# SSM front: u-block stores and adaLN product scaling moved from the GpSimd queue to ScalarE, with earlier partial-sum loading in the scan

A Trainium2 kernel in raw Bass, reviewed for correctness before it was run.

## The reference

~~~python
import math
import jax, jax.numpy as jnp
from jax import lax
import numpy as np
D_MODEL = 1024
BATCH = 1
SEQ = 4096
DEPTH = 2
N_MIXERS = 2
N_SSM_LAYERS = (DEPTH + 1) // 2
N_CONV_LAYERS = DEPTH // 2
SSM_WIDTH = D_MODEL
SSM_GROUP = 16
SSM_GROUPS = SSM_WIDTH // SSM_GROUP
SSM_STATE = 64
SSM_CHUNK = 128
DT_MIN = 0.001
DT_MAX = 0.1
CONV_WIDTH = D_MODEL
CONV_K = 3
N_GROUPS = 4
EXPERTS_PER_GROUP = 8
N_EXPERTS = N_GROUPS * EXPERTS_PER_GROUP
TOP_K = 2
D_EXPERT = D_MODEL // 2
RMS_EPS = 1e-6
kernel_name = 'hybrid_s5_shortconv_hier_moe'
def rmsnorm(x, g):
    x32 = x.astype(jnp.float32)
    y = x32 * lax.rsqrt(jnp.mean(x32 * x32, axis=-1, keepdims=True) + RMS_EPS)
    return (y * g.astype(jnp.float32)).astype(x.dtype)
def modulate(h, shift, scale):
    return h * (1 + scale[:, None, :]) + shift[:, None, :]
def _complex_affine_combine(e1, e2):
    a1r, a1i, b1r, b1i = e1
    a2r, a2i, b2r, b2i = e2
    return (a2r * a1r - a2i * a1i,
            a2r * a1i + a2i * a1r,
            a2r * b1r - a2i * b1i + b2r,
            a2r * b1i + a2i * b1r + b2i)
def s5_mixer(h, w_in, lam_re, lam_im, log_dt, b_re, b_im, c_re, c_im, d_skip, w_glu):
    f32 = jnp.float32
    bsz, seq, _ = h.shape
    u = (h @ w_in).astype(f32)
    lr, li = lam_re.astype(f32), lam_im.astype(f32)
    dt = jnp.exp(log_dt.astype(f32))[:, None]
    mag = jnp.exp(lr * dt)
    ab_re = mag * jnp.cos(li * dt)
    ab_im = mag * jnp.sin(li * dt)
    den = lr * lr + li * li
    cf_re = ((ab_re - 1) * lr + ab_im * li) / den
    cf_im = (ab_im * lr - (ab_re - 1) * li) / den
    br, bi = b_re.astype(f32), b_im.astype(f32)
    bb_re = cf_re[..., None] * br - cf_im[..., None] * bi
    bb_im = cf_re[..., None] * bi + cf_im[..., None] * br
    cr, ci = c_re.astype(f32), c_im.astype(f32)
    n_chunks = seq // SSM_CHUNK
    uc = u.reshape(bsz, n_chunks, SSM_CHUNK, SSM_GROUPS, SSM_GROUP).transpose(1, 0, 2, 3, 4)
    blk_shape = (bsz, SSM_CHUNK, SSM_GROUPS, SSM_STATE)
    a_re = jnp.broadcast_to(ab_re, blk_shape)
    a_im = jnp.broadcast_to(ab_im, blk_shape)
    def chunk_step(carry, u_blk):
        h_re, h_im = carry
        bu_re = jnp.einsum('btgk,gpk->btgp', u_blk, bb_re)
        bu_im = jnp.einsum('btgk,gpk->btgp', u_blk, bb_im)
        A_re, A_im, S_re, S_im = lax.associative_scan(
            _complex_affine_combine, (a_re, a_im, bu_re, bu_im), axis=1)
        st_re = S_re + A_re * h_re[:, None] - A_im * h_im[:, None]
        st_im = S_im + A_re * h_im[:, None] + A_im * h_re[:, None]
        y = (jnp.einsum('btgp,gkp->btgk', st_re, cr)
             - jnp.einsum('btgp,gkp->btgk', st_im, ci))
        return (st_re[:, -1], st_im[:, -1]), y
    h0 = jnp.zeros((bsz, SSM_GROUPS, SSM_STATE), f32)
    _, ys = lax.scan(chunk_step, (h0, h0), uc)
    y = ys.transpose(1, 0, 2, 3, 4).reshape(bsz, seq, SSM_WIDTH) + d_skip.astype(f32) * u
    y = jax.nn.gelu(y).astype(h.dtype)
    val, gate = jnp.split(y @ w_glu, 2, axis=-1)
    return val * jax.nn.sigmoid(gate)
def short_conv_mixer(h, w_in, conv_w, w_out):
    b_g, c_g, v = jnp.split(h @ w_in, 3, axis=-1)
    u = c_g * v
    z = lax.conv_general_dilated(
        u, conv_w[:, None, :].astype(u.dtype), window_strides=(1,),
        padding=[(CONV_K - 1, 0)], dimension_numbers=('NWC', 'WIO', 'NWC'),
        feature_group_count=CONV_WIDTH)
    return (b_g * z) @ w_out
def hier_moe(h, wg, bg, we, be, w1, w3, w2):
    f32 = jnp.float32
    bsz, seq, d = h.shape
    T = bsz * seq
    hf = h.reshape(T, d)
    g_prob = jax.nn.softmax((hf @ wg).astype(f32) + bg.astype(f32), axis=-1)
    gp, gi = lax.top_k(g_prob, 1)
    e_logits = ((hf @ we).astype(f32) + be.astype(f32)).reshape(T, N_GROUPS, EXPERTS_PER_GROUP)
    e_sel = jnp.take_along_axis(e_logits, gi[:, :, None], axis=1)[:, 0]
    ev, ei = lax.top_k(e_sel, TOP_K)
    wts = gp * jax.nn.softmax(ev, axis=-1)
    eid = gi * EXPERTS_PER_GROUP + ei
    flat_e = eid.reshape(-1)
    order = jnp.argsort(flat_e)
    tok = order // TOP_K
    sizes = jnp.bincount(flat_e, length=N_EXPERTS).astype(jnp.int32)
    xs = hf[tok]
    a = lax.ragged_dot(xs, w1, sizes)
    b = lax.ragged_dot(xs, w3, sizes)
    o = lax.ragged_dot(jax.nn.silu(a) * b, w2, sizes)
    o = o * wts.reshape(-1)[order][:, None].astype(o.dtype)
    y = jnp.zeros_like(hf).at[tok].add(o)
    return y.reshape(bsz, seq, d)
def setup_inputs(seed: int = 0) -> dict:
    f32 = jnp.float32
    key = jax.random.key(seed)
    ks = jax.random.split(key, 32)
    def nrm(k, shape, scale):
        return jax.random.normal(k, shape, f32) * scale
    n_idx = jnp.arange(SSM_STATE, dtype=f32)
    ssm_shape = (N_SSM_LAYERS, SSM_GROUPS, SSM_STATE)
    return {
        'x': nrm(ks[0], (BATCH, SEQ, D_MODEL), 1.0),
        'c': nrm(ks[1], (BATCH, D_MODEL), 1.0),
        'ada_w': nrm(ks[2], (DEPTH, D_MODEL, 6 * D_MODEL), 0.1 * D_MODEL ** -0.5),
        'ada_b': nrm(ks[3], (DEPTH, 6 * D_MODEL), 0.02),
        'norm1_g': 1.0 + nrm(ks[4], (DEPTH, D_MODEL), 0.02),
        'norm2_g': 1.0 + nrm(ks[5], (DEPTH, D_MODEL), 0.02),
        'ssm_w_in': nrm(ks[6], (N_SSM_LAYERS, D_MODEL, SSM_WIDTH), D_MODEL ** -0.5),
        'ssm_lam_re': -0.5 + nrm(ks[7], ssm_shape, 0.01),
        'ssm_lam_im': math.pi * n_idx + nrm(ks[8], ssm_shape, 0.01),
        'ssm_log_dt': jax.random.uniform(ks[9], (N_SSM_LAYERS, SSM_GROUPS), f32,
                                         math.log(DT_MIN), math.log(DT_MAX)),
        'ssm_b_re': nrm(ks[10], (N_SSM_LAYERS, SSM_GROUPS, SSM_STATE, SSM_GROUP), (2 * SSM_GROUP) ** -0.5),
        'ssm_b_im': nrm(ks[11], (N_SSM_LAYERS, SSM_GROUPS, SSM_STATE, SSM_GROUP), (2 * SSM_GROUP) ** -0.5),
        'ssm_c_re': nrm(ks[12], (N_SSM_LAYERS, SSM_GROUPS, SSM_GROUP, SSM_STATE), SSM_STATE ** -0.5),
        'ssm_c_im': nrm(ks[13], (N_SSM_LAYERS, SSM_GROUPS, SSM_GROUP, SSM_STATE), SSM_STATE ** -0.5),
        'ssm_d': nrm(ks[14], (N_SSM_LAYERS, SSM_WIDTH), 1.0),
        'ssm_w_glu': nrm(ks[15], (N_SSM_LAYERS, SSM_WIDTH, 2 * D_MODEL), SSM_WIDTH ** -0.5),
        'conv_w_in': nrm(ks[16], (N_CONV_LAYERS, D_MODEL, 3 * CONV_WIDTH), D_MODEL ** -0.5),
        'conv_w': nrm(ks[17], (N_CONV_LAYERS, CONV_K, CONV_WIDTH), CONV_K ** -0.5),
        'conv_w_out': nrm(ks[18], (N_CONV_LAYERS, CONV_WIDTH, D_MODEL), CONV_WIDTH ** -0.5),
        'moe_wg': nrm(ks[19], (DEPTH, D_MODEL, N_GROUPS), D_MODEL ** -0.5),
        'moe_bg': nrm(ks[20], (DEPTH, N_GROUPS), 0.01),
        'moe_we': nrm(ks[21], (DEPTH, D_MODEL, N_EXPERTS), D_MODEL ** -0.5),
        'moe_be': nrm(ks[22], (DEPTH, N_EXPERTS), 0.01),
        'moe_w1': nrm(ks[23], (DEPTH, N_EXPERTS, D_MODEL, D_EXPERT), D_MODEL ** -0.5),
        'moe_w3': nrm(ks[24], (DEPTH, N_EXPERTS, D_MODEL, D_EXPERT), D_MODEL ** -0.5),
        'moe_w2': nrm(ks[25], (DEPTH, N_EXPERTS, D_EXPERT, D_MODEL), D_EXPERT ** -0.5),
        'final_g': 1.0 + nrm(ks[26], (D_MODEL,), 0.02),
    }
def reference(x, c, ada_w, ada_b, norm1_g, norm2_g,
              ssm_w_in, ssm_lam_re, ssm_lam_im, ssm_log_dt, ssm_b_re, ssm_b_im,
              ssm_c_re, ssm_c_im, ssm_d, ssm_w_glu,
              conv_w_in, conv_w, conv_w_out,
              moe_wg, moe_bg, moe_we, moe_be, moe_w1, moe_w3, moe_w2, final_g):
    cond = jax.nn.silu(c)
    for i in range(DEPTH):
        mod = cond @ ada_w[i] + ada_b[i]
        sh1, sc1, g1, sh2, sc2, g2 = jnp.split(mod, 6, axis=-1)
        hn = modulate(rmsnorm(x, norm1_g[i]), sh1, sc1)
        j = i // N_MIXERS
        if i % N_MIXERS == 0:
            out = s5_mixer(hn, ssm_w_in[j], ssm_lam_re[j], ssm_lam_im[j], ssm_log_dt[j],
                           ssm_b_re[j], ssm_b_im[j], ssm_c_re[j], ssm_c_im[j],
                           ssm_d[j], ssm_w_glu[j])
        else:
            out = short_conv_mixer(hn, conv_w_in[j], conv_w[j], conv_w_out[j])
        x = x + (1 + g1)[:, None, :] * out
        hn = modulate(rmsnorm(x, norm2_g[i]), sh2, sc2)
        x = x + (1 + g2)[:, None, :] * hier_moe(hn, moe_wg[i], moe_bg[i], moe_we[i], moe_be[i],
                                                moe_w1[i], moe_w3[i], moe_w2[i])
    return rmsnorm(x, final_g)
_drawn_inputs = setup_inputs
def setup_inputs(seed=0):
    import zlib
    import numpy as np
    out = dict(_drawn_inputs(seed))
    spreads = {}
    factors = {}
    for name, (base, spread) in spreads.items():
        noise = np.random.default_rng([zlib.crc32(name.encode()), seed]).standard_normal(out[name].shape)
        drawn = base * np.exp(spread * noise) if base else spread * noise
        out[name] = __import__('jax').numpy.asarray(drawn.astype(out[name].dtype))
    for name, factor in factors.items():
        out[name] = (out[name] * factor).astype(out[name].dtype)
    return out
~~~

## The kernel before

This version passed the check below.

Parts that the change does not touch are left out, as marked.

~~~python
from contextlib import ExitStack
import numpy as np
import concourse.bass as bass
from concourse import mybir
F32 = mybir.dt.float32
F32R = mybir.dt.float32r
I32 = mybir.dt.int32
ALU = mybir.AluOpType
ACT = mybir.ActivationFunctionType
AX = mybir.AxisListType
P = 128
D = 1024
KD = D // P
T = 4096
NT = T // P
HALF = 512
L = T // P
G, S, CH = 64, 64, 16
KB = L * CH // P
SB = L // KB
BG = 4
NB = G // BG
NG, EG, NE = 4, 8, 32
FE = 512
KF = FE // P
TILES = 2 * T // P + NE - 1
SLOTS = (TILES + 1) * P
EPS = 1e-6
LINE = 512
MOD = 6 * D
# ... lines 31 to 38 left out
def at(i, s, d=0, slots=2):
    return i + (s + d) // slots, (s + d) % slots
def pairs(eng, n, body):
    body(0, True, False)
    with eng.Fori(1, n - 1) as i:
        body(i, False, False)
    body(n - 1, False, True)
def each(n, body):
    for i in range(n):
        body(i, i == 0, i == n - 1)
class Core:
    def __init__(self, nc, ctx):
        self.nc, self.ctx = nc, ctx
    def sem(self, name, n=None):
        if n is None:
            return self.nc.alloc_semaphore(name)
        return [self.nc.alloc_semaphore(f"{name}{i}") for i in range(n)]
# ... lines 56 to 58 left out
    def line_up(self, ctx, name, shape):
        if 4 * int(np.prod(shape[1:])) >= 2048:
            gap = -(-(-self.nc.sbuf_base // 32) * 32) % LINE
            if gap:
                ctx.enter_context(self.nc.sbuf_tensor(name + "_gap", [P, gap // 4], F32))
    def sb(self, ctx, name, shape, dt=F32):
        self.line_up(ctx, name, shape)
        return ctx.enter_context(self.nc.sbuf_tensor(name, shape, dt))
# ... lines 67 to 77 left out
    def ps(self, ctx, name, shape):
        return ctx.enter_context(self.nc.psum_tensor(name, shape, F32))
# ... lines 80 to 104 left out
class PartialSums:
    SLOTS = 3
    def __init__(self, core, ctx, tag, cond, w, b, out):
        self.cond, self.b, self.out = cond, b, out
        self.w = w.rearrange("(k p) (q n) -> q k p n", p=P, n=HALF)
# ... lines 110 to 113 left out
        self.acc, self.zero = core.sb(ctx, f"{tag}_ada_sum", [P, HALF]), core.sb(ctx, f"{tag}_ada_bias_row", [P, HALF])
    def load(self, pool, n):
        s = n % self.SLOTS
        pool.dma_start(self.buf[s][:], self.w[n // KD][n % KD]).then_inc(self.ld[s], 16)
    def load_bias(self, pool, q):
        pool.dma_start(self.zero[0:1, :], self.b[:, q * HALF:(q + 1) * HALF]).then_inc(self.bias, 16)
    def clear(self, pool):
        pool.memset(self.zero[:], 0.0).then_inc(self.step, 1)
        pool.wait_ge(self.step, 1)
    def start(self, pool):
        self.load_bias(pool, 0)
        for n in range(self.SLOTS):
            self.load(pool, n)
    def run(self, pool, first, end):
        for n in range(first * KD, end * KD):
            q, k, s = n // KD, n % KD, n % self.SLOTS
            pool.wait_ge(self.ld[s], 16 * (n // self.SLOTS) + 16)
            if k == 0:
                pool.wait_ge(self.bias, 16 * q + 16)
                if q >= 1:
                    pool.wait_ge(self.st, 16 * q)
            pool.tensor_scalar(self.buf[s][:], self.buf[s][:], self.cond[:, 1, k:k + 1], None, ALU.mult).then_inc(self.step, 1)
            pool.wait_ge(self.step, 2 * n + 2)
            pool.tensor_tensor(self.acc[:], self.buf[s][:], self.zero[:] if k == 0 else self.acc[:], ALU.add) \
                .then_inc(self.step, 1)
            pool.wait_ge(self.step, 2 * n + 3)
            if n + self.SLOTS < self.chunks * KD:
                self.load(pool, n + self.SLOTS)
            if k == 0 and q + 1 < self.chunks:
                self.load_bias(pool, q + 1)
            if k == KD - 1:
                pool.dma_start(self.out[q], self.acc[:]).then_inc(self.st, 16)
    def finish(self, pool):
        pool.wait_ge(self.st, 16 * self.chunks)
def load_mod(sp, mod_dram, layer, which, dst, sem):
    sp.dma_start(dst, row(mod_dram[layer:layer + 1, :], which * D, D)).then_inc(sem, 16)
def fold_scale(dve, chain, gain, scale):
    chain(dve.scalar_tensor_tensor(out=gain, in0=scale, scalar=1.0, in1=gain, op0=ALU.add, op1=ALU.mult))
def ssm_front(core, ident, x, norm_g, w_in, lam_re, lam_im, log_dt, b_re, b_im, c_re, c_im, d_skip, tab, u_stage, u_halves, u_dram, rot_dram, cond,
              c_in, ada_w, ada_b, partial):
    nc = core.nc
    TWO_PI = 2 * np.pi
    C1 = 6.28125
    C2 = float(np.float32(TWO_PI - C1))
    BLK, QUARTERS, LANES = 4, 4, 32
    FINE, COARSE = 8, L * 4 // 8
    x_view = x.rearrange("b (c t) d -> t c (b d)", t=L)
    u_view = u_dram.rearrange("g c (n f) -> n c g f", f=BLK * CH)
    ada_view = ada_w[0].rearrange("(k p) n -> k p n", p=P)
    CHUNKS = (0, 1, 2, 3, 5, 6, 7, 8, 8)
    t_ld, rows_ld, x_half, y_half = (core.sem(f"t_{n}_loaded") for n in ("lam", "rows", "b", "b_swapped"))
    t_step, rows_ready, lam_tp, lam_out = (core.sem(f"t_{n}") for n in ("dve_step", "rows_ready", "lam_turned", "lam_out"))
    c_tp, to_act, to_dve, t_done = (core.sem(f"t_{n}") for n in ("c_turned", "for_act", "from_act", "coefficients"))
    sw, skip_ld, p_step = core.sem("t_clear_step"), core.sem("t_skip_loaded"), core.sem("t_power_step")
    powers, turns = core.sem("t_powers"), core.sem("t_turns")
    rot_step, rot_ready, rot_st = core.sem("t_rot_step"), core.sem("t_rot_ready"), core.sem("t_rot_stored", 2)
    c_ld, b_ld, cond_ready = core.sem("mod_c_loaded"), core.sem("mod_b_loaded"), core.sem("mod_cond")
    m_ld, m_row, m_row_out, m_mm = core.sem("mod_w_loaded", KD), core.sem("mod_row"), core.sem("mod_row_out"), core.sem("mod_spread")
    gain_ld, shift_out = core.sem("a_gain_loaded"), core.sem("a_shift_out")
    w_ld, x_ld = core.sem("a_w_loaded", KD), core.sem("a_x_loaded", 2)
    w_hi_ready, w_ready = core.sem("a_w_hi_ready"), core.sem("a_w_split")
    step, var, std = core.sem("a_dve_step"), core.sem("a_var_ready", 2), core.sem("a_std_ready", 2)
    hn_ready = core.sem("a_hn_ready", 2)
    tp, thi, tlo = core.sem("a_transposed", 2), core.sem("a_hT_hi", 2), core.sem("a_hT_lo", 2)
    mm, ev = core.sem("a_product", 2), core.sem("a_evacuated", 2)
    blk_ready, blk_stored = core.sem("a_block_ready"), core.sem("a_block_stored", 2)
    stage_free, ones_set = core.sem("a_stage_free"), core.sem("a_ones_set")
    with ExitStack() as ctx:
        gain = core.sb(ctx, "a_gain", [P, D])
        shift, shift_at = core.sb_at(ctx, "a_shift", [P, D])
        w_raw, w_lo = core.raw_low(ctx, "a_w", [P, KD, D])
        w_hi, w_hi_at = core.sb_at(ctx, "a_w_hi", [P, KD, D], F32R)
        xb = core.sbs(ctx, "a_x", 2, [P, D])
        hn, hn_at = zip(*(core.sb_at(ctx, f"a_hn{s}", [P, D]) for s in range(2)))
        stat = core.sbs(ctx, "a_stat", 2, [P, 4])
        h_hi, h_hi_at = zip(*(core.sb_at(ctx, f"a_hT_hi{s}", [P, KD, P], F32R) for s in range(2)))
        h_lo, h_lo_at = zip(*(core.sb_at(ctx, f"a_hT_lo{s}", [P, KD, P], F32R) for s in range(2)))
        stage, stage_at = u_stage
        core.line_up(ctx, "a_ada_first", [P, D])
# ... lines 193 to 203 left out
        X, Y = (nc.alloc_sbuf_tensor_at(f"t_b{n}", [P, G, CH], F32, offset=o) for n, o in zip("xy", h_lo_at))
# ... lines 205 to 216 left out
        T_LOADS = 16 * 5
# ... lines 218 to 220 left out
        ROT_FIRST = 4
# ... lines 222 to 229 left out
        def _(sp):
            for h in range(2):
                hs = slice(h * S, h * S + S)
                sp.dma_start(X[hs], (b_re, b_im)[h][0].rearrange("g p c -> p g c")).then_inc(x_half, 16)
            for h in range(2):
                sp.dma_start(lam[0:S, h, :], lam_re[0]).then_inc(t_ld, 16)
# ... lines 236 to 243 left out
            for q in range(KD):
                sp.dma_start(piece(w_raw, q), piece(w_in[0].rearrange("(k p) n -> p k n", p=P), q)).then_inc(w_ld[q], 16)
            def load(i, s):
                sp.wait_ge(hn_ready[s], i)
                sp.dma_start(xb[s][:], x_view[2 * i + s]).then_inc(x_ld[s], 16)
# ... lines 249 to 252 left out
            load(1, 0)
            load(1, 1)
            for i in range(NT // 2):
                for s in range(2):
                    if i + 2 < NT // 2:
                        load(i + 2, s)
                    rot_store(i, s)
            for h in range(2):
                sp.wait_ge(rot_st[h], 16 * NB)
        @block.gpsimd
        def _(pool):
            c = Chain(pool, sw)
            pool.sem_inc(stage_free, 2)
            pool.memset(ones[:], 1.0).then_inc(ones_set, 1)
            c(pool.memset(tab.skip[:], 0.0))
            pool.dma_start(gain[:], row(norm_g[0:1, :], 0, D)).then_inc(gain_ld, 16)
            for i in range(4):
                pool.dma_start(tab.skip[32 * i:32 * i + CH, :], d_skip[0].rearrange("(b i c) -> i c b", i=4, c=CH)[i],
                               allow_slow_non_contiguous=True).then_inc(skip_ld, 16)
            pool.wait_ge(skip_ld, 16 * 4)
            pool.wait_ge(t_done, 1)
            pool.wait_ge(m_mm, QUARTERS)
            c = Chain(pool, p_step)
            tt, ts = pool.tensor_tensor, pool.tensor_scalar
            def unit():
# ... lines 278 to 318 left out
                dr, di = tab.pr[:, :, m + 1:2 * m + 1], tab.pi[:, :, m + 1:2 * m + 1]
                a, b = q1[:, :, 0:m], q2[:, :, 0:m]
                c(tt(dr, sr, mr, ALU.mult))
                c(tt(a, si, mi, ALU.mult))
                c(tt(di, sr, mi, ALU.mult))
                c(tt(b, si, mr, ALU.mult))
                c(tt(dr, dr, a, ALU.subtract))
                c(tt(di, di, b, ALU.add))
                m *= 2
            pool.sem_inc(powers, 1)
            later.clear(pool)
            later.start(pool)
            LAST = NT // BLK - 1
            for n in range(LAST):
                pool.wait_ge(blk_ready, BLK * n + BLK)
                pool.dma_start(u_view[n ^ 1], stage[:, n % 2, :, :]).then_inc(blk_stored[n % 2], 16)
                later.run(pool, CHUNKS[n], CHUNKS[n] + (CHUNKS[n + 1] > CHUNKS[n]))
                pool.wait_ge(blk_stored[n % 2], 16 * (n // 2) + 16)
                pool.sem_inc(stage_free, 1)
                later.run(pool, CHUNKS[n] + 1, CHUNKS[n + 1])
            later.finish(pool)
            for h in range(2):
                hs = slice(h * G // 2, (h + 1) * G // 2)
                pool.wait_ge(ev[1], NT + h + 1)
                pool.dma_start(u_view[LAST ^ 1][:, hs, :], stage[:, LAST % 2, hs, :]).then_inc(u_halves[h], 16)
        @block.vector
        def _(dve):
            c = Chain(dve, t_step)
            tt, ts, stt = dve.tensor_tensor, dve.tensor_scalar, dve.scalar_tensor_tensor
            c(dve.memset(sg[0:S, :], -1.0))
            c(dve.memset(sg[S:P, :], 1.0))
            dve.wait_ge(rows_ld, 32)
            for h in range(2):
                c(ts(crow[:, 1, :, h, :], crow[:, 0, :, 1 - h, :], -1.0, None, ALU.mult))
            c(ts(crow[:, 0, :, 1, :], crow[:, 0, :, 1, :], -1.0, None, ALU.mult))
            dve.sem_inc(rows_ready, 1)
            dve.wait_ge(lam_tp, 1)
# ... lines 356 to 410 left out
            def sum_of_squares(c, i, s):
# ... lines 412 to 415 left out
                dve.tensor_scalar(stat[s][:, 1:2], stat[s][:, 0:1], 1.0 / D, EPS, ALU.mult, ALU.add) \
                   .then_inc(var[s], 1)
            def scaled(c, i, s):
                dve.wait_ge(std[s], i + 1)
                c(dve.reciprocal(stat[s][:, 3:4], stat[s][:, 2:3]))
# ... lines 421 to 474 left out
            for k in range(KD):
                dve.wait_ge(w_hi_ready, k + 1)
                dve.tensor_tensor(piece(w_lo, k), piece(w_raw, k), piece(w_hi, k).bitcast(F32), ALU.subtract) \
                   .then_inc(w_ready, 1)
            def body(i, first, last):
                for s in range(2):
                    if not (last and s == 1):
# ... lines 482 to 488 left out
        def _(pe):
# ... lines 490 to 501 left out
            pe.wait_ge(cond_ready, 1)
            pe.wait_ge(ones_set, 1)
            pe.wait_ge(b_ld, 16)
            lanes = lambda q: slice(q * LANES, (q + 1) * LANES)
# ... lines 506 to 524 left out
            def products(i, s):
                pe.wait_ge(tlo[s], i + 2)
                pe.wait_ge(ev[s], 2 * i + 2)
                for n in range(2):
                    for k in range(KD):
                        if isinstance(i, int) and i + s == 0 and k % 2 == 0:
                            pe.wait_ge(w_ready, 4 * n + k // 2 + 1)
                        last = product(pe, pU[s][:, n, :], (h_hi[s][:, k, :], h_lo[s][:, k, :]),
                                       (w_hi[:, k, bass.ts(n, HALF)], w_lo[:, k, bass.ts(n, HALF)]),
                                       k == 0, k == KD - 1)
                    last.then_inc(mm[s], 1)
            transposes(0, 0)
            def body(i, first, last):
                for s in range(2):
                    if not (last and s == 1):
# ... lines 540 to 543 left out
        def _(act):
            act.dma_start(cond[:, 0, :], c_in.rearrange("b (k p) -> p (b k)", p=P), allow_slow_non_contiguous=True) \
               .then_inc(c_ld, 16)
            act.dma_start(bias[:], ada_b[0:1, 0:2 * D]).then_inc(b_ld, 16)
            for s in range(2):
                act.sem_inc(tlo[s], 1)
                act.sem_inc(ev[s], 2)
            act.wait_ge(c_ld, 16)
            act.activation(cond[:, 1, :], cond[:, 0, :], ACT.Silu).then_inc(cond_ready, 1)
            act.wait_ge(x_half, 32)
            for h in range(2):
# ... lines 555 to 560 left out
            act.activation(ab[:, 4, :], ab[:, 3, :], ACT.Sin)
            act.activation(ab[:, 5, :], ab[:, 3, :], ACT.Sin, scale=0.5).then_inc(to_dve, 1)
            def std_of(i, s):
                act.wait_ge(var[s], i + 1)
                act.activation(stat[s][:, 2:3], stat[s][:, 1:2], ACT.Sqrt).then_inc(std[s], 1)
            def high(i, s):
                act.wait_ge(tp[s], i + 2)
                act.wait_ge(mm[s], 2 * i + 2)
                for h in range(2):
                    act.activation(h_hi[s][:, 4 * h:4 * h + 4, :], pT[s][:, 4 * h:4 * h + 4, :], ACT.Copy) \
                       .then_inc(thi[s], 1)
            def evacuate(i, s):
                t = 2 * i + s
                act.wait_ge(stage_free, t // BLK + 1)
                for n in range(2):
                    act.wait_ge(mm[s], 2 * i + n + 3)
                    act.activation(stage_v[:, bass.ds(t // BLK % 2, 1), n * 32:n * 32 + 32, bass.ds(BLK - 1 - t % BLK, 1), :].squeeze(3).squeeze(1),
                                   pU[s][:, n, :].rearrange("p (g f) -> p g f", f=CH), ACT.Copy) \
                       .then_inc(ev[s], 1)
                act.wait_ge(ev[s], 2 * i + 4)
                act.sem_inc(blk_ready, 1)
            def split(q):
                act.wait_ge(w_ld[q], 16)
                act.activation(piece(w_hi, q), piece(w_raw, q), ACT.Copy).then_inc(w_hi_ready, 1)
            std_of(0, 0)
            act.wait_ge(m_row, 1)
            act.activation(later.zero[:], ps_row, ACT.Copy).then_inc(m_row_out, 1)
            std_of(0, 1)
            act.wait_ge(t_done, 1)
            act.wait_ge(m_mm, QUARTERS)
            act.activation(shift[:], shift_ps, ACT.Copy).then_inc(shift_out, 1)
            split(0)
            split(1)
            high(0, 0)
            for q in range(2, KD):
                split(q)
            def body(i, first, last):
                for s in range(2):
                    if not (last and s == 1):
                        high(*at(i, s, 1))
                    if not last:
                        std_of(*at(i, s, 2))
                    evacuate(i, s)
            pairs(act, NT // 2, body)
def ssm_scan(core, ident, tab, u_stage, u_halves, u_dram, rot_dram, y_dram, k_dram, partial, mod_dram):
    nc = core.nc
    LANES, PAD = 32, (SB - 1) * CH
    y_view = y_dram.rearrange("(c t) (n f) -> n c t f", t=L, f=2 * BG * CH)
    u_ld, zeroed = core.sem("s_u_loaded", BG), core.sem("s_zeroed")
    p_term, o_term = core.sem("s_p_pool_term"), core.sem("s_o_pool_term")
    p_half, o_half = core.sem("s_p_first_term"), core.sem("s_o_first_term")
    p_ready, o_ready = core.sem("s_p_table"), core.sem("s_o_table")
    ut_psum, ut_out = core.sem("s_uT_in_psum"), core.sem("s_uT_out")
    p_psum, p_out = core.sem("s_p_in_psum"), core.sem("s_p_out")
    k_psum, k_out, b_ready = core.sem("s_k_in_psum"), core.sem("s_k_out"), core.sem("s_b_ready")
    k_st, r_ld, pad_st = core.sem("s_k_stored", 2), core.sem("s_r_loaded", 2), core.sem("s_pad_stored", 2)
# ... lines 617 to 622 left out
    FIRST, SUMS = 2 * D, (MOD - 2 * D) // P
    start, diag_set = core.sem("s_dve_start"), core.sem("s_diag_set")
    with ExitStack() as ctx:
# ... lines 626 to 633 left out
        O = [core.sbs(ctx, f"s_o{b}_", BG, [P, L + 1, CH]) for b in range(2)]
        R = [core.sbs(ctx, f"s_r{b}_", BG, [P, L, CH]) for b in range(2)]
# ... lines 636 to 651 left out
        def _(sp):
            def load(i, s):
                for g in range(BG):
                    n = number(i, s, g)
                    sp.wait_ge(ut_psum, n + 1)
                    sp.dma_start(flat(us[g][:]), u_dram[bass.ds(n, 1)].squeeze(0)).then_inc(u_ld[g], 16)
            def load_rot(i, s):
                b = 2 * i + s
                sp.wait_ge(before, b + 1)
                sp.dma_start(rot[s][:].rearrange("p h g c -> p (h g c)"),
                             rot_dram[bass.ds(b, 1)].squeeze(0).rearrange("p h n -> p (h n)")).then_inc(rot_ld[s], 16)
            def toeplitz(i, s):
                b = 2 * i + s
                sp.wait_ge(k_out, b + 1)
                sp.dma_start(k_dram[s][:, PAD:], ks[s][:]).then_inc(k_st[s], 16)
                sp.wait_ge(k_st[s], 16 * i + 16)
                for g in range(BG):
                    moved = bass.AP(tensor=k_dram.tensor, offset=(s * P + g * LANES) * (PAD + L * CH),
                                    ap=[[CH, SB], [PAD + L * CH, CH], [1, L * CH]])
                    sp.dma_start(flat(R[s][g][:]), moved).then_inc(r_ld[s], 16)
            sp.wait_ge(zeroed, BG + 2)
            for s in range(2):
                sp.dma_start(k_dram[s][:, 0:PAD], pad[:]).then_inc(pad_st[s], 16)
            load_rot(0, 0)
            sp.wait_ge(u_halves[0], 16)
            load(0, 0)
            sp.dma_start(part[:].rearrange("p (q n) -> p q n", n=HALF), partial[0:SUMS * P // HALF].rearrange("q p n -> p q n")) \
              .then_inc(sum_ld, 16)
            load_rot(0, 1)
            for s in range(2):
                sp.wait_ge(pad_st[s], 16)
            toeplitz(0, 0)
            sp.wait_ge(u_halves[1], 16)
            load(0, 1)
            def body(i, first, last):
                for s in range(2):
                    if not last:
                        load(i + 1, s)
                        load_rot(i + 1, s)
                    if not (last and s == 1):
                        toeplitz(*at(i, s, 1))
            pairs(sp, NB // 2, body)
        @block.gpsimd
        def _(pool):
# ... lines 696 to 714 left out
            pool.memset(diag[:], 0.0).then_inc(zeroed, 1)
            pool.memset(ones[:], 1.0).then_inc(ones_set, 1)
            term_o(0, 0)
            term_p(0, 0)
            term_p(0, 1)
            def body(i, first, last):
                for s in range(2):
                    if not (last and s == 1):
# ... lines 723 to 727 left out
        def _(dve):
# ... lines 729 to 731 left out
            dve.sem_inc(w_ready, 2)
            def table_p(i, s, gs):
                for g in gs:
                    n = number(i, s, g)
# ... lines 736 to 739 left out
                for g in gs:
# ... lines 741 to 743 left out
                    dve.tensor_tensor(pt[g][:], pt[g][:], t2p[g][:], ALU.add).then_inc(p_ready, 1)
            def table_o(i, s, gs):
                for g in gs:
                    n = number(i, s, g)
# ... lines 748 to 806 left out
            prepare(0, 0, True, True)
            def body(i, first, last):
                for s in range(2):
                    if not (last and s == 1):
# ... lines 811 to 813 left out
        def _(act):
# ... lines 815 to 817 left out
            def prepare(i, s, g):
                n = number(i, s, g)
                act.wait_ge(ut_psum, n + BG + 1)
                act.activation(uT[s][g][:], pU[:], ACT.Copy).then_inc(ut_out, 1)
                act.wait_ge(p_psum, n + BG + 1)
                act.activation(pw[g % 2][:], pP[:], ACT.Copy).then_inc(p_out, 1)
            def feed(i, s, g):
                n = number(i, s, g)
# ... lines 826 to 828 left out
            def swap_v(i, s):
# ... lines 830 to 832 left out
                for h in range(2):
                    act.activation(vs[h * S:h * S + S], pV[s][S - h * S:P - h * S], ACT.Copy).then_inc(v_swapped, 1)
            def swap_g(i, s):
                b = 2 * i + s
                act.wait_ge(g_ready, BG * b + BG)
                act.wait_ge(before, b + 2)
                for h in range(2):
                    act.activation(gs_[h * S:h * S + S], g_[S - h * S:P - h * S], ACT.Copy).then_inc(g_swapped, 1)
            def gelu(i, s, g):
                if s == 0 and g == 0 and i >= 2:
                    act.wait_ge(y_st[i % 2], 16 * (i // 2))
                act.wait_ge(y_psum, number(i, s, g) + 2 * BG + 1)
                q = (s * BG + g) * CH
                act.activation(stage[i % 2][:, :, q:q + CH], pY[g % 2][:], ACT.Gelu_apprx_tanh).then_inc(y_out, 1)
            def store(i, lo, hi):
                act.wait_ge(y_out, 2 * BG * i + hi + 2)
                cols = slice(lo * CH, hi * CH)
                act.dma_start(y_view[i][:, :, cols], stage[i % 2][:, :, cols]).then_inc(y_st[i % 2], 16)
            def sum_copy():
                act.wait_ge(sum_psum, 1)
                act.activation(sums[:], pS[:, 0:SUMS], ACT.Copy).then_inc(sum_out, 1)
            def sum_store():
                act.wait_ge(sumT_psum, 1)
                act.activation(sumsT[:], pS[0:SUMS, SUMS:], ACT.Copy).then_inc(sumT_out, 1)
                act.wait_ge(sumT_out, 1)
                act.dma_start(mod_dram[0:1, FIRST:].rearrange("a (q n) -> (a q) n", n=P), sumsT[:]).then_inc(sum_st, 16)
            act.wait_ge(zeroed, BG + 2)
            for g in range(BG):
                lanes = slice(g * LANES, g * LANES + CH)
                act.activation(diag[lanes, :], ident[lanes, lanes], ACT.Copy).then_inc(diag_set, 1)
            for g in range(BG):
                feed(0, 0, g)
# ... lines 865 to 869 left out
            END = NB // 2 - 1
            def body(i, first, last):
                for s in range(2):
                    more = not (last and s == 1)
# ... lines 874 to 904 left out
        def _(pe):
# ... lines 906 to 955 left out
            def carry(i, s, g):
                if g == 0:
                    pe.wait_ge(before, 2 * i + s + 3)
                pe.matmul(flat(pY[g % 2][:]), sx[s][:, g, :], flat(O[s][g][:])[:, CH:], start=False, stop=True,
                          skip_group_check=True).then_inc(y_psum, 1)
            def part_sums():
                pe.wait_ge(sum_ld, 16)
                pe.wait_ge(ones_set, 1)
                for n in range(SUMS):
                    last = pe.matmul(pS[:, n:n + 1], part[:, n * P:(n + 1) * P], ones[:], start=True, stop=True)
                last.then_inc(sum_psum, 1)
            def part_turned():
                pe.wait_ge(sum_out, 1)
                pe.transpose(pS[0:SUMS, SUMS:], sums[:], ident[:]).then_inc(sumT_psum, 1)
            response(0, 0)
            states(0, 0)
            part_sums()
            def body(i, first, last):
                for s in range(2):
                    more = not (last and s == 1)
                    ii, ss = at(i, s, 1)
                    if more:
                        states(ii, ss)
                        response(ii, ss)
                    if first and s == 0:
                        part_turned()
                    for g in range(BG):
                        inside(i, s, g)
                        carry(i, s, g)
# ... lines 985 to 991 left out
NL = NG + NE
class Routes:
    B = 4
# ... lines 995 to 1001 left out
def project(core, ident, tag, layer, glu, src, w, x_view, norm_g, wg, bg, we, be, mod_dram, x1_dram, hn_dram, routes,
# ... lines 1003 to 1005 left out
    NB_ = (4 if glu else 2)
# ... lines 1007 to 1014 left out
    BT = routes.B
    r_set, r_step, r_mask, r_psum, r_out = (sem(f"route_{n}") for n in ("set", "step", "mask", "in_psum", "read"))
    pad_st = sem("pad_stored") if later is not None else None
    with ExitStack() as ctx:
# ... lines 1019 to 1048 left out
        OH = [room.take(f"oh{k}", [P, BT, NE]) for k in range(2)]
# ... lines 1050 to 1057 left out
        KQ = NB_
# ... lines 1059 to 1111 left out
        def _(pool):
# ... lines 1113 to 1121 left out
            if later is not None:
                sums.clear(pool)
                for h in range(2):
                    pool.dma_start(x1_dram[T:T + P, h * HALF:(h + 1) * HALF], sums.zero[:]).then_inc(pad_st, 16)
                pool.wait_ge(pad_st, 32)
                sums.start(pool)
# ... lines 1128 to 1130 left out
        def _(dve):
# ... lines 1132 to 1136 left out
            def finish(i, s):
                n = 2 * i + s
                c = Chain(dve, step, base + (6 if glu else 5) * n)
                dve.wait_ge(mm, NB_ * n + NB_)
                dve.wait_ge(x_ld[s], 16 * i + 16)
                if glu:
# ... lines 1143 to 1175 left out
            def choose(b):
# ... lines 1177 to 1201 left out
                dve.sem_inc(r_mask, 1)
            def place(b):
                c, tt, red = chosen, dve.tensor_tensor, dve.tensor_reduce
                now = slice(b * BT, b * BT + BT)
# ... lines 1206 to 1227 left out
            c(dve.tensor_scalar(gate1[:], gate1[:], 1.0, None, ALU.add))
            def body(i, first, last):
                for s in range(2):
                    if not (last and s == 1):
# ... lines 1232 to 1246 left out
        def _(act):
# ... lines 1248 to 1250 left out
            def high(i, s):
# ... lines 1252 to 1255 left out
                if not (isinstance(i, int) and i == 0):
                    act.wait_ge(mm, NB_ * (2 * i + s) - NB_)
                raw = pT if glu else srcb[s]
                for h in range(2):
                    act.activation(h_hi[s][:, 4 * h:4 * h + 4, :], raw[:, 4 * h:4 * h + 4, :], ACT.Copy) \
                       .then_inc(thi[s], 1)
            def gate(i, s):
                n = 2 * i + s
                act.wait_ge(var, n + 1)
                for h in range(2):
                    act.wait_ge(mm, NB_ * n + h + 1)
                    act.activation(acc[:, h, :], pM[s][:, 2 + h, :], ACT.Sigmoid).then_inc(gated, 1)
                    if h == 0 and n >= 2:
                        out_lT(*at(i, s, -2))
# ... lines 1270 to 1273 left out
            def out_lT(i, s):
                act.wait_ge(lt_psum, 2 * i + s + 1)
                act.activation(lT[0:64 + NL, :], pH[0:64 + NL, 1, :], ACT.Copy).then_inc(lt_out, 1)
            def out_h(i, s):
                n = 2 * i + s
                act.wait_ge(ht_psum, n + 2)
                act.activation(hT[:], pH[:], ACT.Copy).then_inc(ht_out, 1)
            if glu:
                act.sem_inc(var, 1)
# ... lines 1283 to 1286 left out
            for q in range(KD if glu else 0):
                act.wait_ge(w_ld[q], 16)
                act.activation(piece(w_hi, q), piece(w_raw, q), ACT.Copy).then_inc(w_hi_ready, 1)
            def body(i, first, last):
                for s in range(2):
                    if not (last and s == 1):
# ... lines 1293 to 1305 left out
        def _(pe):
# ... lines 1307 to 1314 left out
            def products(i, s, between=None):
# ... lines 1316 to 1327 left out
                for place, b in enumerate(order):
                    if glu and b == 0:
                        pe.wait_ge(out_read, n + 1)
                    for k in range(KD):
# ... lines 1332 to 1335 left out
                        if glu and isinstance(i, int) and i + s == 0 and k % KQ == 0:
                            pe.wait_ge(w_split, (place * KD + k) // KQ + 1)
                        last = product(pe, pM[s][:, b, :], (h_hi[s][:, k, :], h_lo[s][:, k, :]),
                                       (w_hi[:, k, bass.ts(b, HALF)], w_lo[:, k, bass.ts(b, HALF)]),
                                       k == 0, k == KD - 1)
                    last.then_inc(mm, 1)
            def turned_hn(i, s):
                n = 2 * i + s
# ... lines 1344 to 1369 left out
            if glu:
                turned(0, 0)
            def body(i, first, last):
                for s in range(2):
                    if glu and not (last and s == 1):
# ... lines 1375 to 1385 left out
def moe(core, ident, tag, layer, routes, table, w1, w3, w2, mod_dram, hn_dram, x1_dram, partial=None, next_w=None):
# ... lines 1387 to 1389 left out
    ZS = TILES + 3
# ... lines 1391 to 1407 left out
    with ExitStack() as ctx:
# ... lines 1409 to 1426 left out
        OH = [room.take(f"oh{k}", [P, NT, NE]) for k in range(2)]
# ... lines 1428 to 1431 left out
        B = [room.take(f"hot_lane{s}", [P, GRP, P]) for s in range(2)]
        E = [room.take(f"hot_col{s}", [P, GRP, ZS]) for s in range(2)]
        A = [room.take(f"hot_values{s}", [P, GRP, 2 * ZS]) for s in range(2)]
# ... lines 1435 to 1454 left out
        def _(sp):
# ... lines 1456 to 1463 left out
            if partial is not None:
                sp.dma_start(part[:], partial.rearrange("q p n -> p q n")).then_inc(p_ld, 16)
            sp.dma_start(flat(gate2[:]), row(mod_dram[layer:layer + 1, :], G2 * D, D)).then_inc(gate_ld, 16)
            load_w2(0, 0)
# ... lines 1468 to 1491 left out
        def _(pool):
# ... lines 1493 to 1501 left out
            def gather(t, prior):
                pool.wait_ge(xt_psum, prior) if prior is not None else pool.wait_ge(slots_ready, 1)
                pool.tensor_copy(gx[:], gidx[:, bass.ds(t, 1)]).then_inc(gi_ready, 1)
                pool.wait_ge(gi_ready, t + 1)
                pool.sem_inc(gath, 1)
# ... lines 1507 to 1509 left out
            def scatter(t):
                pool.wait_ge(o_out, 2 * t + 4)
                pool.tensor_copy(sx[:], sidx[:, bass.ds(t, 1)]).then_inc(si_ready, 1)
                pool.wait_ge(si_ready, t + 1)
                pool.sem_inc(scat, 1)
# ... lines 1515 to 1527 left out
        def _(pe):
# ... lines 1529 to 1538 left out
            if partial is not None:
                pe.wait_ge(p_ld, 16)
                pe.wait_ge(setup, 6)
                for q in range(PARTS):
                    if q >= 2:
                        pe.wait_ge(p_out, q - 1)
                    pe.matmul((pA, pB)[q % 2][0:1, :], one[:], part[:, q, :], start=True, stop=True).then_inc(p_mm, 1)
            def turn_x(t):
                pe.wait_ge(x_ld, 16 * t + 16)
# ... lines 1548 to 1620 left out
        def _(act):
            def w13_high(e, s, round_, q):
                m, k = q // W13Q, 2 * (q % W13Q)
                act.wait_ge(w13_ld[s][m][k // 4], 16 * round_ + 16)
                act.activation(W13[s][2][:, m, k:k + 2, :], W13[s][0][:, m, k:k + 2, :], ACT.Copy).then_inc(w13_hi, 1)
            def w2_split(e, t, n):
                act.wait_ge(w2_ld[n], 16 * e + 16)
                act.wait_ge(o_psum, 2 * t + n + 1)
                for k in (0, 2):
                    act.activation(w2_high[:, n, k:k + 2, :], w2_raw[:, n, k:k + 2, :], ACT.Copy).then_inc(w2_hi, 1)
            def x_high(t, q, first=False):
                act.wait_ge(xt_psum, t + 1)
                if not first:
                    act.wait_ge(b_mm, 2 * t + q - 1)
                act.activation(xT_hi[:, 4 * q:4 * q + 4, :], pX[:, 4 * q:4 * q + 4, :], ACT.Copy).then_inc(xt_hi, 1)
            def h_high(t):
                for q in range(2):
# ... lines 1638 to 1672 left out
            if partial is not None:
                for q in range(PARTS):
                    act.wait_ge(p_mm, q + 1)
                    if q >= ROWS:
                        act.wait_ge(p_st[q % ROWS], 16 * (q // ROWS))
                    act.activation(prow[:, q % ROWS, :], (pA, pB)[q % 2][0:1, :], ACT.Copy).then_inc(p_out, 1)
                    act.wait_ge(p_out, q + 1)
                    act.dma_start(mod_dram[layer + 1:layer + 2, q * HALF:(q + 1) * HALF], prow[:, q % ROWS, :]).then_inc(p_st[q % ROWS], 16)
# ... lines 1681 to 1703 left out
            if next_w is not None:
                for k in range(KD):
                    act.wait_ge(n_ld[k], 16)
                    act.activation(n_hi[:, k, :, :], n_raw[:, k, :, :], ACT.Copy).then_inc(n_high, 1)
        @block.vector
        def _(dve):
# ... lines 1710 to 1872 left out
def final_norm(core, tag, x_dram, gain_src, out):
    nc = core.nc
    W = 8
# ... lines 1876 to 1931 left out
def conv_in(core, ident, tag, x_dram, norm_g, mod_row, w_in, conv_w, hT_dram, z_dram, w_next, n_raw, n_lo, n_hi, next_at, first_w, n_src):
    nc = core.nc
    NC_, MC = 4, 2
    W = P * MC
    TB, TPB = T // HALF, HALF // P
    GROUPS = 3 * MC
# ... lines 1938 to 2248 left out
def program(nc, x, c, ada_w, ada_b, norm1_g, norm2_g, ssm_w_in, ssm_lam_re, ssm_lam_im, ssm_log_dt, ssm_b_re,
            ssm_b_im, ssm_c_re, ssm_c_im, ssm_d, ssm_w_glu, conv_w_in, conv_w, conv_w_out, moe_wg, moe_bg, moe_we,
            moe_be, moe_w1, moe_w3, moe_w2, final_g, out):
    dram = lambda name, shape, dt=F32: nc.dram_tensor(name, shape, dt).ap()
# ... lines 2253 to 2291 left out
_INS = ["x", "c", "ada_w", "ada_b", "norm1_g", "norm2_g", "ssm_w_in", "ssm_lam_re", "ssm_lam_im", "ssm_log_dt",
        "ssm_b_re", "ssm_b_im", "ssm_c_re", "ssm_c_im", "ssm_d", "ssm_w_glu", "conv_w_in", "conv_w", "conv_w_out",
        "moe_wg", "moe_bg", "moe_we", "moe_be", "moe_w1", "moe_w3", "moe_w2", "final_g"]
_OUTS = [((1, T, D), "float32")]
def kernel(**inputs):
# ... lines 2297 to 2302 left out
    for name in _INS:
        a = _np.ascontiguousarray(inputs[name])
        arrays[f"in_{name}_dram"] = a
        args.append(nc.dram_tensor(f"in_{name}_dram", a.shape, _mybir.dt.from_np(a.dtype), kind="ExternalInput").ap())
    for i, (shape, dtype) in enumerate(_OUTS):
        dt = _mybir.dt.from_np(_np.dtype(dtype))
        args.append(nc.dram_tensor(f"out_{i}_dram", shape, dt, kind="ExternalOutput").ap())
# ... lines 2310 to 2313 left out
~~~

## The change

The change takes work off GpSimd in the first phase. ScalarE now multiplies each adaLN weight slab by its condition column, spread over 21 row tiles, and GpSimd only adds the slabs and stores the sums. ScalarE also issues the stores of the evacuated u blocks itself, so the `blk_ready`/`stage_free` handshake goes away, and its tile loop is fully unrolled so that slots and thresholds are constants. In the scan, the partial sums and the second rotation table are loaded before the wait for u, and TensorE reduces the sums first.

~~~diff
--- before.py
+++ after.py
@@ -142,8 +142,28 @@
             if k == 0 and q + 1 < self.chunks:
                 self.load_bias(pool, q + 1)
             if k == KD - 1:
                 pool.dma_start(self.out[q], self.acc[:]).then_inc(self.st, 16)
+    def scaled(self, act, n, done):
+        s = n % self.SLOTS
+        act.wait_ge(self.ld[s], 16 * (n // self.SLOTS) + 16)
+        act.activation(self.buf[s][:], self.buf[s][:], ACT.Copy, scale=self.cond[:, 1, n % KD:n % KD + 1]).then_inc(done, 1)
+    def added(self, pool, n, done):
+        q, k, s = n // KD, n % KD, n % self.SLOTS
+        pool.wait_ge(done, n + 1)
+        if k == 0:
+            pool.wait_ge(self.bias, 16 * q + 16)
+            if q >= 1:
+                pool.wait_ge(self.st, 16 * q)
+        pool.tensor_tensor(self.acc[:], self.buf[s][:], self.zero[:] if k == 0 else self.acc[:], ALU.add) \
+            .then_inc(self.step, 1)
+        pool.wait_ge(self.step, n + 2)
+        if n + self.SLOTS < self.chunks * KD:
+            self.load(pool, n + self.SLOTS)
+        if k == 0 and q + 1 < self.chunks:
+            self.load_bias(pool, q + 1)
+        if k == KD - 1:
+            pool.dma_start(self.out[q], self.acc[:]).then_inc(self.st, 16)
     def finish(self, pool):
         pool.wait_ge(self.st, 16 * self.chunks)
 def load_mod(sp, mod_dram, layer, which, dst, sem):
     sp.dma_start(dst, row(mod_dram[layer:layer + 1, :], which * D, D)).then_inc(sem, 16)
@@ -159,9 +179,9 @@
     FINE, COARSE = 8, L * 4 // 8
     x_view = x.rearrange("b (c t) d -> t c (b d)", t=L)
     u_view = u_dram.rearrange("g c (n f) -> n c g f", f=BLK * CH)
     ada_view = ada_w[0].rearrange("(k p) n -> k p n", p=P)
-    CHUNKS = (0, 1, 2, 3, 5, 6, 7, 8, 8)
+    SUMS_FROM, SUMS_OVER, LAST = 9, 21, NT // BLK - 1
     t_ld, rows_ld, x_half, y_half = (core.sem(f"t_{n}_loaded") for n in ("lam", "rows", "b", "b_swapped"))
     t_step, rows_ready, lam_tp, lam_out = (core.sem(f"t_{n}") for n in ("dve_step", "rows_ready", "lam_turned", "lam_out"))
     c_tp, to_act, to_dve, t_done = (core.sem(f"t_{n}") for n in ("c_turned", "for_act", "from_act", "coefficients"))
     sw, skip_ld, p_step = core.sem("t_clear_step"), core.sem("t_skip_loaded"), core.sem("t_power_step")
@@ -175,10 +195,10 @@
     step, var, std = core.sem("a_dve_step"), core.sem("a_var_ready", 2), core.sem("a_std_ready", 2)
     hn_ready = core.sem("a_hn_ready", 2)
     tp, thi, tlo = core.sem("a_transposed", 2), core.sem("a_hT_hi", 2), core.sem("a_hT_lo", 2)
     mm, ev = core.sem("a_product", 2), core.sem("a_evacuated", 2)
-    blk_ready, blk_stored = core.sem("a_block_ready"), core.sem("a_block_stored", 2)
-    stage_free, ones_set = core.sem("a_stage_free"), core.sem("a_ones_set")
+    blk_stored = core.sem("a_block_stored", 2)
+    ada_scaled, ones_set = core.sem("a_ada_scaled"), core.sem("a_ones_set")
     with ExitStack() as ctx:
         gain = core.sb(ctx, "a_gain", [P, D])
         shift, shift_at = core.sb_at(ctx, "a_shift", [P, D])
         w_raw, w_lo = core.raw_low(ctx, "a_w", [P, KD, D])
@@ -261,9 +281,8 @@
                 sp.wait_ge(rot_st[h], 16 * NB)
         @block.gpsimd
         def _(pool):
             c = Chain(pool, sw)
-            pool.sem_inc(stage_free, 2)
             pool.memset(ones[:], 1.0).then_inc(ones_set, 1)
             c(pool.memset(tab.skip[:], 0.0))
             pool.dma_start(gain[:], row(norm_g[0:1, :], 0, D)).then_inc(gain_ld, 16)
             for i in range(4):
@@ -327,21 +346,11 @@
                 m *= 2
             pool.sem_inc(powers, 1)
             later.clear(pool)
             later.start(pool)
-            LAST = NT // BLK - 1
-            for n in range(LAST):
-                pool.wait_ge(blk_ready, BLK * n + BLK)
-                pool.dma_start(u_view[n ^ 1], stage[:, n % 2, :, :]).then_inc(blk_stored[n % 2], 16)
-                later.run(pool, CHUNKS[n], CHUNKS[n] + (CHUNKS[n + 1] > CHUNKS[n]))
-                pool.wait_ge(blk_stored[n % 2], 16 * (n // 2) + 16)
-                pool.sem_inc(stage_free, 1)
-                later.run(pool, CHUNKS[n] + 1, CHUNKS[n + 1])
+            for n in range(later.chunks * KD):
+                later.added(pool, n, ada_scaled)
             later.finish(pool)
-            for h in range(2):
-                hs = slice(h * G // 2, (h + 1) * G // 2)
-                pool.wait_ge(ev[1], NT + h + 1)
-                pool.dma_start(u_view[LAST ^ 1][:, hs, :], stage[:, LAST % 2, hs, :]).then_inc(u_halves[h], 16)
         @block.vector
         def _(dve):
             c = Chain(dve, t_step)
             tt, ts, stt = dve.tensor_tensor, dve.tensor_scalar, dve.scalar_tensor_tensor
@@ -570,16 +579,27 @@
                     act.activation(h_hi[s][:, 4 * h:4 * h + 4, :], pT[s][:, 4 * h:4 * h + 4, :], ACT.Copy) \
                        .then_inc(thi[s], 1)
             def evacuate(i, s):
                 t = 2 * i + s
-                act.wait_ge(stage_free, t // BLK + 1)
-                for n in range(2):
-                    act.wait_ge(mm[s], 2 * i + n + 3)
-                    act.activation(stage_v[:, bass.ds(t // BLK % 2, 1), n * 32:n * 32 + 32, bass.ds(BLK - 1 - t % BLK, 1), :].squeeze(3).squeeze(1),
-                                   pU[s][:, n, :].rearrange("p (g f) -> p g f", f=CH), ACT.Copy) \
+                n, place = t // BLK, BLK - 1 - t % BLK
+                if t % BLK == 0 and n >= 2:
+                    act.wait_ge(blk_stored[n % 2], 16 * (n // 2))
+                for h in range(2):
+                    act.wait_ge(mm[s], 2 * i + h + 3)
+                    gs = slice(h * G // 2, (h + 1) * G // 2)
+                    act.activation(stage_v[:, n % 2, gs, place, :], pU[s][:, h, :].rearrange("p (g f) -> p g f", f=CH), ACT.Copy) \
                        .then_inc(ev[s], 1)
-                act.wait_ge(ev[s], 2 * i + 4)
-                act.sem_inc(blk_ready, 1)
+                    if t % BLK == BLK - 1 and n == LAST:
+                        act.wait_ge(ev[s], 2 * i + h + 3)
+                        act.dma_start(u_view[n ^ 1][:, gs, :], stage[:, n % 2, gs, :]).then_inc(u_halves[h], 16)
+                    if h == 0 and 0 <= t - SUMS_FROM < SUMS_OVER:
+                        chunks = later.chunks * KD
+                        for k in range(chunks * (t - SUMS_FROM) // SUMS_OVER, chunks * (t - SUMS_FROM + 1) // SUMS_OVER):
+                            later.scaled(act, k, ada_scaled)
+                if t % BLK == BLK - 1 and n < LAST:
+                    act.wait_ge(ev[0], 2 * i + 4)
+                    act.wait_ge(ev[1], 2 * i + 4)
+                    act.dma_start(u_view[n ^ 1], stage[:, n % 2, :, :]).then_inc(blk_stored[n % 2], 16)
             def split(q):
                 act.wait_ge(w_ld[q], 16)
                 act.activation(piece(w_hi, q), piece(w_raw, q), ACT.Copy).then_inc(w_hi_ready, 1)
             std_of(0, 0)
@@ -600,9 +620,9 @@
                         high(*at(i, s, 1))
                     if not last:
                         std_of(*at(i, s, 2))
                     evacuate(i, s)
-            pairs(act, NT // 2, body)
+            each(NT // 2, body)
 def ssm_scan(core, ident, tab, u_stage, u_halves, u_dram, rot_dram, y_dram, k_dram, partial, mod_dram):
     nc = core.nc
     LANES, PAD = 32, (SB - 1) * CH
     y_view = y_dram.rearrange("(c t) (n f) -> n c t f", t=L, f=2 * BG * CH)
@@ -668,17 +688,17 @@
                 for g in range(BG):
                     moved = bass.AP(tensor=k_dram.tensor, offset=(s * P + g * LANES) * (PAD + L * CH),
                                     ap=[[CH, SB], [PAD + L * CH, CH], [1, L * CH]])
                     sp.dma_start(flat(R[s][g][:]), moved).then_inc(r_ld[s], 16)
+            sp.dma_start(part[:].rearrange("p (q n) -> p q n", n=HALF), partial[0:SUMS * P // HALF].rearrange("q p n -> p q n")) \
+              .then_inc(sum_ld, 16)
             sp.wait_ge(zeroed, BG + 2)
             for s in range(2):
                 sp.dma_start(k_dram[s][:, 0:PAD], pad[:]).then_inc(pad_st[s], 16)
             load_rot(0, 0)
+            load_rot(0, 1)
             sp.wait_ge(u_halves[0], 16)
             load(0, 0)
-            sp.dma_start(part[:].rearrange("p (q n) -> p q n", n=HALF), partial[0:SUMS * P // HALF].rearrange("q p n -> p q n")) \
-              .then_inc(sum_ld, 16)
-            load_rot(0, 1)
             for s in range(2):
                 sp.wait_ge(pad_st[s], 16)
             toeplitz(0, 0)
             sp.wait_ge(u_halves[1], 16)
@@ -966,11 +986,11 @@
                 last.then_inc(sum_psum, 1)
             def part_turned():
                 pe.wait_ge(sum_out, 1)
                 pe.transpose(pS[0:SUMS, SUMS:], sums[:], ident[:]).then_inc(sumT_psum, 1)
+            part_sums()
             response(0, 0)
             states(0, 0)
-            part_sums()
             def body(i, first, last):
                 for s in range(2):
                     more = not (last and s == 1)
                     ii, ss = at(i, s, 1)
~~~

## The check

The check is the build for the chip, then a run in the instruction-level simulator with its race detector on. The run must end, and the outputs must be finite and agree with the reference within bounds. The ways it can end:

A. it passes
B. a data race: two accesses to the same memory (SBUF, PSUM or DRAM) that nothing orders, a PSUM bank conflict among them
C. a semaphore race: a wait that different increments can meet, or an increment or clear that is not ordered with a wait and can change what the wait sees
D. deadlock or hang: instructions wait on each other for ever, whether the build finds the cycle, the simulator stops, or the run times out
E. NaN or inf turns up in an output or on the way
F. wrong values: finite, but they differ from the reference by more than the check allows
G. a read of memory that was never written or still holds another tile's data, or an access out of bounds
H. the build refuses the kernel: no space, an operand or instruction that the hardware rules do not allow, or a check of the builder such as low-precision accumulation
I. the chip stops the program with an error

## The review, before the run

**u block stores (highest risk).** `NT // BLK` is 8, so blocks n = 0..7 alternate between two stage slots and LAST = 7. Blocks 0..6 are stored with `act.dma_start(u_view[n ^ 1], stage[:, n % 2, :, :]).then_inc(blk_stored[n % 2], 16)`. Block 7 goes out in two halves on `u_halves`.

The only remaining wait on these stores is `if t % BLK == 0 and n >= 2: act.wait_ge(blk_stored[n % 2], 16 * (n // 2))`.
- Slot 0: n=2 waits for 16, n=4 for 32, n=6 for 48. These cover blocks 0, 2 and 4.
- Slot 1: n=3 waits for 16, n=5 for 32, n=7 for 48. These cover blocks 1, 3 and 5.
- Block 6 raises `blk_stored[0]` to 64, and no wait for 64 exists.

The old GpSimd loop waited `16 * (n // 2) + 16` for every n up to 6 before it issued the halves. `u_halves` therefore implied that all blocks had landed. The explicit wait behind that implication is now gone for block 6.

The scan's `load` reads all of `u_dram[n]`, including slice 7 of the last dimension, which block 6 writes (6 ^ 1 = 7). It waits only on `u_halves`. `blk_stored` is not passed to `ssm_scan`, and `later.finish` waits only on the sums' `st`.

A block exit does not appear to cover DMAs either: SP explicitly waits on `rot_st`, and `u_halves` is carried into the next phase. The Trainium skill's "DMA: Bandwidth & Descriptors" says completion is not FIFO per issuing engine and that a dependent DMA must wait on the earlier one's semaphore.

This leaves a DRAM write and read unordered, unless the later `u_halves` stores on the same queue cover block 6's. Timing will probably hide it from the values, but a happens-before detector should report it.

**Last halves.** They wait only on `ev[1]` (33 and 34), while tile 30 signals `ev[0]`. ScalarE completes in order, and the passing code already relies on that: the first `Sin` has no increment and the second signals `to_dve`. Tile 28 is also covered by TensorE's `ev[0]` wait. Safe.

**Middle blocks.** Both `ev[0]` and `ev[1]` are awaited at 2i+4, which matches a preset of 2 plus two per trip. Safe.

**Adas: counts.** `later.chunks * KD` is 64 if chunks is 8, as the 4096 summed columns imply. The floor split over t = 9..29 covers 0..63 exactly once. `done` reaches n+1 per product. `step` is 1 after `clear` and n+2 after add n, which matches the wait. Safe.

**Adas: buffers.** The order is load → `ld[s]` → ScalarE scale → `ada_scaled` → GpSimd add → `step` → next load. `acc` is guarded by `st` and the bias row by `bias`. GpSimd's add n waits on ScalarE's product n, and ScalarE's product n only on lower-numbered work of GpSimd, so there is no cycle. Safe.

**cond on ScalarE.** It is written early by ScalarE itself. The later `act.wait_ge(m_mm, QUARTERS)` follows TensorE's `cond_ready` wait. Safe.

**Indexing.** `stage_v[:, n % 2, gs, place, :]` gives the same [P, 32, CH] as the old squeezed view. `each` passes Python integers, so the branches on `t` are legal. Copy with a [P,1] scale fits the ACTIVATE form; small build risk.

**Scan order.** `load_rot(0, 1)` needs `before` ≥ 2. The carry threshold 2i+s+3 implies a preset of 2, so it does not depend on u. `part_sums` depends only on `sum_ld` and `ones_set`, so moving it first adds no cycle. Placement of `part` is not visible; if it shares stage slot 0, it meets the same missing wait.

**Numerics.** One fp32 multiply then one add, as before.

**Least trust:** block 6's store, whose completion nobody observes. The main doubt is whether the detector treats same-queue DMAs as ordered.

A 29%, B 60%, C 2%, D 2%, E 1%, F 2%, G 1%, H 3%, I 0%.

Forecast: B.

## The result

The version failed with a semaphore race.

~~~text
SemaphoreRace: Pool (I-2673) clears semaphore 168:a_block_stored0 from 64 to 0 but is not ordered after these increments of it, which may then land after it:
  Activation (I-2604) (incremented it to 64)
~~~

## The repair

A later version passed the same check. Against the failing version:

~~~diff
--- before.py
+++ after.py
@@ -616,18 +616,20 @@
                 split(q)
             def body(i, first, last):
                 for s in range(2):
                     if not (last and s == 1):
                         high(*at(i, s, 1))
                     if not last:
                         std_of(*at(i, s, 2))
                     evacuate(i, s)
             each(NT // 2, body)
+            for k in range(2):
+                act.wait_ge(blk_stored[k], 16 * ((LAST + 1 - k) // 2))
 def ssm_scan(core, ident, tab, u_stage, u_halves, u_dram, rot_dram, y_dram, k_dram, partial, mod_dram):
     nc = core.nc
     LANES, PAD = 32, (SB - 1) * CH
     y_view = y_dram.rearrange("(c t) (n f) -> n c t f", t=L, f=2 * BG * CH)
     u_ld, zeroed = core.sem("s_u_loaded", BG), core.sem("s_zeroed")
     p_term, o_term = core.sem("s_p_pool_term"), core.sem("s_o_pool_term")
     p_half, o_half = core.sem("s_p_first_term"), core.sem("s_o_first_term")
     p_ready, o_ready = core.sem("s_p_table"), core.sem("s_o_table")
     ut_psum, ut_out = core.sem("s_uT_in_psum"), core.sem("s_uT_out")
~~~

## Why

**The fault.** The change moved the stores of the u blocks from GpSimd to ScalarE and lost the wait for one of them. `NT // BLK` is 8, so `LAST` is 7, and the line

`act.dma_start(u_view[n ^ 1], stage[:, n % 2, :, :]).then_inc(blk_stored[n % 2], 16)`

runs for n = 0..6. Slot 0 takes n = 0, 2, 4 and 6, which raise `blk_stored[0]` to 16, 32, 48 and 64. The store that reaches 64 is therefore block 6, issued by `evacuate` at t = 27 (27 // 4 = 6, 27 % 4 = 3). By this count it is the tool's I-2604.

The only printed waits left on these semaphores are `act.wait_ge(blk_stored[n % 2], 16 * (n // 2))` at the start of blocks 2 to 7. On slot 0 they ask for 16, 32 and 48. There is no block 8, so nothing asks for 64. On slot 1, block 7 asks for 48, which covers all of blocks 1, 3 and 5.

Before the change, GpSimd ran `pool.wait_ge(blk_stored[n % 2], 16 * (n // 2) + 16)` for n = 0..6, and the last trip waited for 64. That loop was deleted. What GpSimd still waits for in the shown code (such as `ada_scaled`, the bias and the `st` of `later.finish`) does not tell it that block 6 has landed.

**The message.** GpSimd later sets `blk_stored[0]` back to 0; that code is not printed. The store's increment comes when the DMA completes, not when ScalarE issues it. No wait stands between that completion and the clear, so the increment "may then land after it". The simulated value was already 64, so in this run it had landed. The checker objects to the missing order.

The tool names only that increment. The three earlier ones are ordered even by the printed code. ScalarE waits for 48 at t = 24, then issues the last `scaled` at t = 29, and GpSimd's last `added` waits for that.

**The repair.** After `each(NT // 2, body)` it adds `act.wait_ge(blk_stored[k], 16 * ((LAST + 1 - k) // 2))`. For k = 0 this is 16 * (8 // 2) = 64, the missing wait. For k = 1 it is 16 * (7 // 2) = 48, which block 7 has already waited for, so that trip adds nothing. The repaired version passed, so ScalarE's last wait in this phase must be ordered before GpSimd's clear, although that joining code is left out.

This is a cure. ScalarE does not leave the phase until block 6 has landed in DRAM. If the same join also holds back the scan, as is likely, the scan's loads of `u_dram` and any reuse of the stage slot are ordered too. The repair touches nothing else: the split into `scaled` and `added`, the unrolled loop, the `u_halves` stores and the reordered scan stayed and passed.

**Not settled.** It is not shown where the clear stands, or whether semaphore 168 is used again.

## On a chip

It could do harm: by the Trainium skill's "DMA: Bandwidth & Descriptors", a DMA's full increment of 16 is reached only when all its data has landed, and completion is not FIFO per issuing engine. An increment landing after the clear would leave `blk_stored[0]` above zero, which would matter if the semaphore is used again (not shown). About four row tiles of work lie between the issue and the end of the phase, so it would probably show seldom; no chip run is shown.

## The review in hindsight

The review found the cause and chose another letter. It counted the waits on both slots and wrote "Block 6 raises `blk_stored[0]` to 64, and no wait for 64 exists", which is exactly the increment the tool names.

The step that fell short comes after it: "This leaves a DRAM write and read unordered." C was left at 2% with no line of argument.

The clear itself is in code left out above, so it could not have been read. Two things in the printed code pointed that way. The two SSM phases each allocate dozens of semaphores, while the Trainium skill's overview gives 256 per NeuronCore, which makes clearing and reuse between phases likely. The phase also closes some of its DMA streams with final waits, such as `sp.wait_ge(rot_st[h], 16 * NB)` and `later.finish(pool)`. The review quoted `rot_st` only as evidence that a block exit does not cover DMAs. If a clear comes at the end of a phase, it probably comes before the next phase's reads, so the semaphore race is likely to be the first report.

## What to carry to other kernels

When DMA stores move to another engine, write down the final value of each completion semaphore and find the wait that asks for it. A wait that guards slot reuse covers a store if another use of the slot follows in the loop, so look separately for the wait on each slot's last store. An unobserved last increment can endanger the clear or reuse of the semaphore as well as the data, so consider both when predicting which report comes first. Check that the wait is ordered before the clear and before every reader of the data; here the version with a wait at the end of the issuing engine's stream passed the check.
